# A change to a kernel

A Trainium2 kernel in raw Bass. Each change is traced through the code before it is run; then its result is given, and at the end why.

## The inputs

From the reference program:

~~~python
D_MODEL = 2048
BATCH = 1
SEQ = 512
DEPTH = 1
ATTN_HEADS = 8
ATTN_QK_DIM = 64
ATTN_V_DIM = 2 * ATTN_QK_DIM
ATTN_QK_WIDTH = ATTN_HEADS * 2 * ATTN_QK_DIM
ATTN_WIDTH = ATTN_HEADS * ATTN_V_DIM
Q_BLOCK = 128
MLSTM_HEADS = 4
MLSTM_QK_DIM = 128
MLSTM_V_DIM = 256
MLSTM_QK_WIDTH = MLSTM_HEADS * MLSTM_QK_DIM
MLSTM_WIDTH = MLSTM_HEADS * MLSTM_V_DIM
CONV_WIDTH = 4
CHUNK = 64
N_MEM = 256
CROSS_HEADS = 4
CROSS_HEAD_DIM = 128
CROSS_WIDTH = CROSS_HEADS * CROSS_HEAD_DIM
D_FF = 4 * D_MODEL
EPS = 1e-6
IN_WIDTHS = (ATTN_QK_WIDTH, ATTN_QK_WIDTH, ATTN_WIDTH, 2 * MLSTM_QK_WIDTH, MLSTM_WIDTH, MLSTM_WIDTH, MLSTM_HEADS, MLSTM_HEADS, D_MODEL, D_MODEL)
IN_WIDTH = sum(IN_WIDTHS)
kernel_name = "hybrid_diffattn_mlstm_gated_block"
_drawn_inputs = setup_inputs
def setup_inputs(seed: int = 0) -> dict:
    key = jax.random.key(seed)
    ks = iter(jax.random.split(key, 40))
    f32 = jnp.float32
    def normal(shape, scale):
        return jax.random.normal(next(ks), shape, f32) * scale
    def gain(shape):
        return 1.0 + normal(shape, 0.02)
    L = DEPTH
    return {
        "x": normal((BATCH, SEQ, D_MODEL), 1.0),
        "mem": normal((BATCH, N_MEM, D_MODEL), 1.0),
        "norm_mix": gain((L, D_MODEL)),
        "w_in": normal((L, D_MODEL, IN_WIDTH), D_MODEL ** -0.5),
        "b_igate": normal((L, MLSTM_HEADS), 0.1),
        "b_fgate": jnp.broadcast_to(jnp.linspace(3.0, 6.0, MLSTM_HEADS, dtype=f32), (L, MLSTM_HEADS)) + normal((L, MLSTM_HEADS), 0.1),
        "conv_w": normal((L, CONV_WIDTH, 2 * MLSTM_QK_WIDTH), CONV_WIDTH ** -0.5),
        "conv_b": normal((L, 2 * MLSTM_QK_WIDTH), 0.02),
        "lam_q1": normal((L, ATTN_QK_DIM), 0.1),
        "lam_k1": normal((L, ATTN_QK_DIM), 0.1),
        "lam_q2": normal((L, ATTN_QK_DIM), 0.1),
        "lam_k2": normal((L, ATTN_QK_DIM), 0.1),
        "attn_norm": gain((L, ATTN_V_DIM)),
        "mlstm_norm": gain((L, MLSTM_WIDTH)),
        "w_attn_br": normal((L, ATTN_WIDTH, D_MODEL), ATTN_WIDTH ** -0.5),
        "w_mlstm_br": normal((L, MLSTM_WIDTH, D_MODEL), MLSTM_WIDTH ** -0.5),
        "w_out": normal((L, D_MODEL, D_MODEL), D_MODEL ** -0.5),
        "norm_cross": gain((L, D_MODEL)),
        "norm_mem": gain((L, D_MODEL)),
        "w_cq": normal((L, D_MODEL, CROSS_WIDTH), D_MODEL ** -0.5),
        "w_ckv": normal((L, D_MODEL, 2 * CROSS_WIDTH), D_MODEL ** -0.5),
        "w_co": normal((L, CROSS_WIDTH, D_MODEL), CROSS_WIDTH ** -0.5),
        "norm_mlp": gain((L, D_MODEL)),
        "w_up": normal((L, D_MODEL, D_FF), D_MODEL ** -0.5),
        "w_down": normal((L, D_FF, D_MODEL), D_FF ** -0.5),
        "norm_final": gain((D_MODEL,)),
    }
def setup_inputs(seed=0):
    import zlib
    import numpy as np
    out = dict(_drawn_inputs(seed))
    spreads = {}
    factors = {'norm_mix': 3.127,
     'b_igate': 64.0,
     'conv_b': 8.0,
     'lam_k1': 8.0,
     'lam_q2': 8.0,
     'attn_norm': 7.312,
     'mlstm_norm': 8.0,
     'norm_cross': 8.0,
     'norm_mem': 8.0,
     'norm_mlp': 9.848,
     'norm_final': 7.45}
    for name, (base, spread) in spreads.items():
        noise = np.random.default_rng([zlib.crc32(name.encode()), seed]).standard_normal(out[name].shape)
        drawn = base * np.exp(spread * noise) if base else spread * noise
        out[name] = __import__('jax').numpy.asarray(drawn.astype(out[name].dtype))
    for name, factor in factors.items():
        out[name] = (out[name] * factor).astype(out[name].dtype)
    return out
~~~

## The kernel

This version passes the check below. Parts that the changes do not touch are left out, as marked.

~~~python
import math
from contextlib import ExitStack
import numpy as np
import concourse.bass as bass
from concourse import mybir
F32 = mybir.dt.float32
F32R = mybir.dt.float32r
ACT = mybir.ActivationFunctionType
ALU = mybir.AluOpType
AX = mybir.AxisListType.X
P = 128
SEQ = 512
D = 2048
NT = SEQ // P
KD = D // P
MEM = 256
MT = MEM // P
HEADS = 8
QK = 64
MH = 4
MV = 256
CH = 4
CONV = 4
D_FF = 4 * D
EPS = 1e-6
# ... lines 26 to 34 stand in the diff
G_CKV, G_QK, G_V, G_GATE, G_MO, G_MQK, G_MV = 0, 8, 24, 32, 64, 72, 80
# ... lines 36 to 43 stand in the diff
    return 3 * blk - (2 if blk >= 2 else 0)
class Steps:
    def __init__(self, eng, sem):
        self.eng, self.sem, self.n, self.turn = eng, sem, 0, 0
    def __call__(self, ins):
# ... lines 49 to 51 left out
def hybrid_layer(nc, x, mem, norm_mix, w_in, b_igate, b_fgate, conv_w, conv_b, lam_q1, lam_k1, lam_q2, lam_k2,
                 attn_norm, mlstm_norm, w_attn_br, w_mlstm_br, w_out, norm_cross, norm_mem, w_cq, w_ckv, w_co,
                 norm_mlp, w_up, w_down, norm_final, out):
    ds = bass.ds
    KB = 1024
    NG = NT * MH
    def at(name, offset, shape, dt=F32):
        return nc.alloc_sbuf_tensor_at(name, shape, dt, offset=int(offset))
# ... lines 60 to 74 left out
    turn_mark = const("turn_mark", [P, 1])
# ... lines 76 to 82 left out
    prob_scale = const("prob_scale", [P, 1])
# ... lines 84 to 91 left out
    x_sums = const("x_sums", [P, NT, 4])
    c_sum, c_var, c_rs, c_scale, c_neg, m_sum, m_var, m_inv, f_sum, f_var, f_rs = (
# ... lines 94 to 97 left out
    RAW = cursor[0]
    V_MIX, V_MEM, V_CROSS, V_MLP, V_TAP, V_CB, V_ATT, V_ML, N_VEC = 0, 16, 32, 48, 64, 96, 104, 105, 113
    raw = [at(f"raw{s}", RAW + s * 8 * KB, [P, GR, BLK]) for s in range(4)]
    whi = [at(f"whi{s}", RAW + (32 + 8 * s) * KB, [P, GR, BLK], F32R) for s in range(2)]
    wlo = [at(f"wlo{s}", RAW + (48 + 8 * s) * KB, [P, GR, BLK], F32R) for s in range(2)]
    A = RAW + 64 * KB
    act_hi = at("act_hi", A, [P, KD, SEQ], F32R)
    act_lo = at("act_lo", A + 32 * KB, [P, KD, SEQ], F32R)
    x_junk = [at(f"x_junk{t}", A + t * 8 * KB, [P, D]) for t in range(NT)]
    mem_junk = [at(f"mem_junk{t}", A + (32 + t * 8) * KB, [P, D]) for t in range(MT)]
    vec_rows = at("vec_rows", A + 48 * KB, [P, P])
    hmT = at("hmT", A, [P, KD // 2, SEQ])
    moT = at("moT", A + 16 * KB, [P, KD // 2, SEQ])
    y1T = at("y1T", A + 32 * KB, [P, KD, SEQ])
    R = A + 64 * KB
    memT_hi = at("memT_hi", R, [P, KD, MEM], F32R)
# ... lines 114 to 121 stand in the diff
    R2 = R + 32 * KB
    xs = at("xs", R2, [P, NT, D])
# ... lines 124 to 137 left out
    S = R2 + 32 * KB + 256
    mem_sb = at("mem_sb", S + 4 * KB, [P, MT, D])
    junk = at("junk", S, [P, SEQ])
# ... lines 141 to 155 left out
    state = at("state", M0 + 3648, [P, MH, MV + 1])
    ysum = [at(f"ysum{b}", M0 + 2 * b * KB, [P, SEQ]) for b in range(2)]
# ... lines 158 to 168 stand in the diff
    gates_dram = nc.dram_tensor("gates_scratch", [10, P, 4 * SEQ], F32).ap()
    sem = nc.alloc_semaphore
    vec_loaded, lam_loaded, if_loaded, fin_loaded = (
        sem(n) for n in ("vec_loaded", "lam_loaded", "if_loaded", "fin_loaded"))
    mo_loaded = [sem(f"mo_loaded{a}") for a in range(2)]
    x_again = [sem(f"x_again{j}") for j in range(4)]
    x_loaded = [sem(f"x_loaded{t}") for t in range(NT)]
    m_loaded = [sem(f"m_loaded{t}") for t in range(MT)]
    raw_loaded = [sem(f"raw_loaded{s}") for s in range(4)]
    gate_loaded = [sem(f"gate_loaded{b}") for b in range(2)]
    gate_stored, out_stored = sem("gate_stored"), sem("out_stored")
    hi_ready, lo_ready, granule_used, bank_full = (sem(n) for n in ("hi_ready", "lo_ready", "granule_used", "bank_full"))
    bank_free = [sem(f"bank_free{m}") for m in range(4)]
    dve_step, act_step, pool_step = sem("dve_step"), sem("act_step"), sem("pool_step")
    pool_const, vec_full, vec_ready, mem_ss, mem_rs, rs_diag_ok, rs_row_full, rs_row_ok, memT_full, memT_hi_ok, memT_lo_ok = (
        sem(n) for n in ("pool_const", "vec_full", "vec_ready", "mem_ss", "mem_rs", "rs_diag_ok", "rs_row_full",
                         "rs_row_ok", "memT_full", "memT_hi_ok", "memT_lo_ok"))
    x_ss, x_rs, x_scaled, xT_full, xT_hi_ok, xT_lo_ok = (
        sem(n) for n in ("x_ss", "x_rs", "x_scaled", "xT_full", "xT_hi_ok", "xT_lo_ok"))
    lam_dots, lam_exp, lam_val, lam_full, neg_lam_ok = (
        sem(n) for n in ("lam_dots", "lam_exp", "lam_val", "lam_full", "neg_lam_ok"))
    qk_hi_ok, qk_ready, scores_full, max_ready, probs_ready, mix_ready, mixT_full, mixT_ready = (
        sem(n) for n in ("qk_hi_ok", "qk_ready", "scores_full", "max_ready", "probs_ready", "mix_ready", "mixT_full", "mixT_ready"))
    att_full, att_ms, att_rs, att_scaled, attT_full, att_hi, att_lo = (
        sem(n) for n in ("att_full", "att_ms", "att_rs", "att_scaled", "attT_full", "att_hi", "att_lo"))
    wif_hi_ok, wif_lo_ok, if_full, ifT_ready, if_cols_full, abs_ready, soft_ready, logf_ready, cum_full, u_ready, uT_full, cm_ready, cm_full = (
        sem(n) for n in ("wif_hi_ok", "wif_lo_ok", "if_full", "ifT_ready", "if_cols_full", "abs_ready", "soft_ready", "logf_ready", "cum_full",
                         "u_ready", "uT_full", "cm_ready", "cm_full"))
    pack_ready, weight_ready, conv_first, silu_exp, mqk_ready, vaug_ones = (
        sem(n) for n in ("pack_ready", "weight_ready", "conv_first", "silu_exp", "mqk_ready", "vaug_ones"))
    diag_ready, dqk_full, masked_ready, e_ready, w_ready, n_full, c_full, c_ready = (
        sem(n) for n in ("diag_ready", "dqk_full", "masked_ready", "e_ready", "w_ready", "n_full", "c_full", "c_ready"))
    inter_ready, den_ready, h_sq, h_rs_ok, h_ready, hT_full, hm_ready, hm_hi, hm_lo = (
        sem(n) for n in ("inter_ready", "den_ready", "h_sq", "h_rs_ok", "h_ready", "hT_full", "hm_ready", "hm_hi", "hm_lo"))
    ys_ready, y_hi, y_lo, x1_sq, c_stat, c_rs_ok, x1T_full, x1T_hi, x1T_lo = (
        sem(n) for n in ("ys_ready", "y_hi", "y_lo", "x1_sq", "c_stat", "c_rs_ok", "x1T_full", "x1T_hi", "x1T_lo"))
# ... lines 205 to 213 stand in the diff
        else:
            eng.wait_ge(granule_used, turn * per + (n_last + 1))
    def freed(blk, m, turn=0):
# ... lines 217 to 222 stand in the diff
    def rows(w):
        return w[0].rearrange("(k p) n -> p k n", p=P)
    w_in_v, w_abr_v, w_mbr_v, w_out_v = rows(w_in), rows(w_attn_br), rows(w_mlstm_br), rows(w_out)
    w_cq_v, w_ckv_v, w_co_v, w_up_v, w_down_v = rows(w_cq), rows(w_ckv), rows(w_co), rows(w_up), rows(w_down)
    def cols(k, n=P):
        return slice(k * n, (k + 1) * n)
# ... lines 229 to 231 left out
    def _(sp):
        def load(n, slot, src, turn=0, per=0):
            if n >= 4:
                sp.wait_ge(lo_ready, turn * per + (n - 3))
            sp.dma_start(raw[slot][:], src).then_inc(raw_loaded[slot], 16)
        for t in range(MT):
            sp.dma_start(mem_sb[:, t, :], mem_v[:, t, :]).then_inc(m_loaded[t], 16)
        for first, count, src in ((V_MIX, 16, norm_mix), (V_MEM, 16, norm_mem), (V_CROSS, 16, norm_cross),
                                  (V_MLP, 16, norm_mlp), (V_CB, 8, conv_b), (V_ATT, 1, attn_norm), (V_ML, 8, mlstm_norm)):
# ... lines 241 to 296 left out
        for g in range(2, 4):
            load(G_OUT + g, g, w_out_v[:, GR * g:GR * g + GR, 0:BLK])
            residual(g)
        wide_blocks(w_out_v, G_OUT, 0, 1, 4)
        for g in range(4):
# ... lines 302 to 321 stand in the diff
    def _(pool):
        step = Steps(pool, pool_step)
# ... lines 324 to 350 left out
        def inv_rms_loop(turns, sums, eps, var, out_ap, ready, done):
            base = step.n
            with pool.Fori(0, turns) as i:
                step.turn = i
                pool.wait_ge(ready, i + 1)
                step(nc.gpsimd.tensor_tensor(var[:], sums[:], eps[:], ALU.add))
                nc.gpsimd.tensor_tensor(out_ap[:], var[:], half_neg[:, 0:1], ALU.pow).then_inc(done, 1)
            step.turn, step.n = 0, base + turns
        inv_rms_loop(HEADS * NT, o_ms, eps_att, o_var, o_rs, att_ms, att_rs)
# ... lines 360 to 367 stand in the diff
        step = Steps(act, act_step)
        def split(n, turn=0, per=0):
            act.wait_ge(raw_loaded[n % 4], turn * (per * 4) + (n // 4 + 1) * 16)
            if n >= 2:
                act.wait_ge(granule_used, turn * per + (n - 1))
            nc.scalar.activation(whi[n % 2][:], raw[n % 4][:], ACT.Copy).then_inc(hi_ready, 1)
        def evac(blk, m, n_last, dst, src, turn=0, last_bank=3):
# ... lines 375 to 414 left out
        def score_operands_hi(h, first=False):
# ... lines 416 to 430 left out
        score_operands_hi(0, first=True)
# ... lines 432 to 441 left out
        def attention_head(h, first=False, last=False):
# ... lines 443 to 467 left out
        attention_head(0, first=True)
# ... lines 469 to 550 left out
        def squares(blk, m, j, done, before, turn=0):
            act.wait_ge(bank_free[m], freed(blk, m, turn))
            if before is not None:
                act.wait_ge(done, before)
            nc.scalar.activation(junk[:], xs[:, m, cols(j, BLK)], ACT.Square, accum_out=x_sums[:, m, j:j + 1]).then_inc(done, 1)
# ... lines 556 to 574 left out
        def cross_exponentials(h):
# ... lines 576 to 578 left out
            for t in range(NT):
                nc.scalar.activation(cprob[h % 2][:, t, :], score_bank(h, t // 2)[:, cols(t % 2, MEM)], ACT.Exp,
                                     bias=c_nm[:, h % 2, t:t + 1], scale=c_scale[:, t:t + 1],
                                     accum_out=c_den[:, h % 2, t:t + 1]).then_inc(cexp_ready, 1)
        cross_exponentials(0)
        evac(B_CQ, 3, G_CQ + 3, cqT[:, 3, :], acc[3][:])
        for h in range(CH):
# ... lines 586 to 589 left out
            if h + 2 < CH:
                cross_exponentials(h + 2)
            act.wait_ge(co_full, h + 1)
# ... lines 593 to 634 stand in the diff
        def split(n, turn=0, per=0):
            dve.wait_ge(hi_ready, turn * per + (n + 1))
            nc.vector.tensor_tensor(wlo[n % 2][:], raw[n % 4][:], whi[n % 2][:].bitcast(F32), ALU.subtract).then_inc(lo_ready, 1)
        def transposed_lo(k, hi_ok, bank, dst, hi, gain, done):
# ... lines 639 to 716 left out
        def attention_head(h, last=False):
# ... lines 718 to 749 left out
        step.n = base + HEADS * steps_per_head
# ... lines 751 to 990 left out
        for h in range(CH):
# ... lines 992 to 997 left out
            if h + 1 < CH:
                cross_normalize(h + 1)
# ... lines 1000 to 1007 stand in the diff
                wait_bank(dve, B_CO + j, m, G_CO + j)
                nc.vector.tensor_tensor(xs[:, m, cols(j, BLK)], acc[m][:], xs[:, m, cols(j, BLK)], ALU.add).then_inc(bank_free[m], 1)
        def mlp_scale():
            dve.wait_ge(x2_sq, 16)
# ... lines 1012 to 1075 stand in the diff
                    tile_input=None):
            hooks = hooks or {}
            for g in range(granules):
                for piece in hooks.get((g, 0), ()):
                    piece()
# ... lines 1081 to 1084 left out
                slot = (n + g) % 2
                for m in range(banks):
                    if g == 0 and blk + m > 0 and uses_before(blk, m) > 0:
                        pe.wait_ge(bank_free[m], turn * blk_per + uses_before(blk, m))
                    for k in range(GR):
# ... lines 1090 to 1092 left out
                        first, last = g == 0 and k == 0, g == granules - 1 and k == GR - 1
# ... lines 1094 to 1103 left out
        def features(a_hi, a_lo):
            return lambda m, k, s, i: (whi[s][:, i, cols(m)], wlo[s][:, i, cols(m)], a_hi[:, k, :], a_lo[:, k, :])
        def tokens(a_hi, a_lo):
            return lambda m, k, s, i: (a_hi[:, k, cols(m)], a_lo[:, k, cols(m)], whi[s][:, i, :], wlo[s][:, i, :])
# ... lines 1108 to 1117 left out
            def piece():
                if k == 3:
                    pe.wait_ge(vec_ready, 1)
                if k >= 4:
                    pe.wait_ge(memT_hi_ok, k - 3)
                    pe.wait_ge(memT_lo_ok, k - 3)
                transposes(mem_sb, MT, k, memT_full)
# ... lines 1125 to 1136 left out
        hooks = {(k // 4 - 2, k % 4 + 1): [memory_tile(k)] for k in range(8, KD)}
        hooks[2, 1] = [memory_scales]
        product(B_CKV, G_CKV, 4, features(memT_hi, memT_lo), width=MEM, inputs=memory_input, hooks=hooks)
        def mixer_input(k):
            def piece():
                pe.wait_ge(x_scaled, NT)
                if k == 0:
                    pe.wait_ge(rs_row_ok, 1)
                if k >= 4:
                    pe.wait_ge(xT_hi_ok, k - 3)
                    pe.wait_ge(xT_lo_ok, k - 3)
                transposes(xs, NT, k, xT_full)
# ... lines 1149 to 1174 left out
                def piece():
                    pe.wait_ge(mix_ready, h * NT + (g + 1))
                    for t in range(g + 1):
                        ins = nc.tensor.transpose(aux[2][:, cols(t)], wmix[:, cols(t)], ident[:])
                    ins.then_inc(mixT_full, 1)
                return piece
            def values(g):
                def piece():
                    pe.wait_ge(mixT_ready, h * NT + (g + 1))
                    for t in range(g + 1):
                        ins = nc.tensor.matmul(aux[3][:, 0:P], wmixT[:, cols(t)], av[:, t, ds(h * P, P)],
                                               start=t == 0, stop=t == g)
                    ins.then_inc(att_full, 1)
                return piece
            def output_transpose(g):
                def piece():
                    pe.wait_ge(att_scaled, h * NT + (g + 1))
                    nc.tensor.transpose(aux[3][:, P:2 * P], o_sb[:], ident[:]).then_inc(attT_full, 1)
# ... lines 1193 to 1234 left out
            def piece():
                pe.wait_ge(diag_ready, u + 1)
                if u >= 2:
                    pe.wait_ge(hm_ready, 2 * (u - 1))
                q, k = mqkT[:, h, cols(c)], mqkT[:, MH + h, cols(c)]
                nc.tensor.matmul(aux[0][:, 0:P], ones[:], diag[:], start=True, stop=True)
                nc.tensor.matmul(aux[0][:, P:2 * P], k, q, start=True, stop=True)
                nc.tensor.transpose(aux[0][:, 2 * P:3 * P], k, ident[:]).then_inc(dqk_full, 1)
# ... lines 1243 to 1261 left out
            def piece():
                pe.wait_ge(h_ready, u + 1)
                pe.wait_ge(w_ready, min(u + 2, NG))
                nc.tensor.transpose(aux[0][:, 3 * P:4 * P], num[:, 0:P], ident[:])
                nc.tensor.transpose(aux[3][:, 3 * P:4 * P], num[:, P:2 * P], ident[:]).then_inc(hT_full, 1)
# ... lines 1267 to 1278 left out
        def waits(hi, lo, turn=0, per=0):
            def inputs(g):
                pe.wait_ge(hi, turn * per + GR * (g + 1))
                pe.wait_ge(lo, turn * per + GR * (g + 1))
            return inputs
# ... lines 1284 to 1289 left out
            def piece():
                for m in range(4):
                    pe.wait_ge(bank_free[m], freed(blk + k // 4, m))
                if k >= 4:
                    pe.wait_ge(hi, k - 3)
                    pe.wait_ge(lo, k - 3)
                transposes(xs, NT, k, full)
# ... lines 1297 to 1314 left out
        hooks = {(k // 4 - 2, k % 4 + 1): [x1_tile(k)] for k in range(8, KD)}
        hooks[3, 2] = [lambda: cross_scores(0)]
        hooks[3, 4] = [lambda: cross_scores(1)]
        product(B_CQ, G_CQ, 4, features(act_hi, act_lo), inputs=waits(x1T_hi, x1T_lo), hooks=hooks)
        for h in range(CH):
            for half in range(MT):
                pe.wait_ge(cprob_ready, NT * (h + 1))
                for t in range(NT):
                    ins = nc.tensor.transpose(aux[2 + half][:, cols(t)], cprob[h % 2][:, t, cols(half)], ident[:])
# ... lines 1324 to 1332 left out
        def x2_tile(k):
            return residual_transposes(k, B_CO, x2T_full, x2T_hi, x2T_lo)
        def x2_tiles(j):
            return {(0, 2): [x2_tile(4 * j)], (0, 3): [x2_tile(4 * j + 1)], (0, 4): [x2_tile(4 * j + 2), x2_tile(4 * j + 3)]}
        def head_output(m, h):
            if m == 0:
                pe.wait_ge(co_lo, h + 1)
        pe.wait_ge(cexp_ready, NT * CH)
# ... lines 1341 to 1356 stand in the diff
        "norm_mlp", "w_up", "w_down", "norm_final"]
def kernel(**inputs):
# ... lines 1359 to 1370 left out
~~~

## The check

Each version is built for the chip and then run in the instruction-level simulator with its race detector on. The run must end, and the outputs must be finite and agree with the reference within bounds. A version can fail by a data race, a semaphore race, a deadlock, NaN or inf, wrong values, a read of memory that it has not written, or a refusal by the build. The simulator fills memory that was never written with NaN and refuses most reads of bytes that still belong to an earlier tile.

## Change 1, to the kernel above

~~~diff
--- before.py
+++ after.py
@@ -26,9 +26,9 @@
 LAM_INIT = 0.8 - 0.6 * math.exp(-0.3 * 0)
 BLK = 512
 GR = 4
-FF_CHUNK = 1024
-FF_TILES = FF_CHUNK // P
-N_FF = D_FF // FF_CHUNK
+FF_CHUNK = 512
+FF_ROUNDS = 7
+BR_TILES = 8
 MASKED = -1.0e30
 C_Q, C_V, C_MQK, C_MV, C_MO = 0, 2048, 3072, 4096, 5120
 C_IF, C_GATES = 6144, 6152
@@ -36,8 +36,17 @@
 G_ABR, G_MBR, G_OUT, G_CQ, G_CO, G_FF = 88, 96, 104, 120, 124, 128
 B_CKV, B_QK, B_V, B_GATE, B_MO, B_MQK, B_MV = 0, 2, 6, 8, 16, 18, 20
 B_ABR, B_MBR, B_OUT, B_CQ, B_CO, B_FF = 22, 26, 30, 34, 35, 39
-FF_GR = 2 * 4 + 4 * 2
-FF_BLK = 6
+PRODUCTS = ("P1", "P2", "P6", "P7", "P5", "P4", "P3")
+WITH_UP = ("P1", "U", "P2", "P6", "U", "P7", "P5", "U", "P4", "P3", "U")
+LAND = {"P1": (0, 0), "P2": (0, 0), "P6": (1, 0), "P7": (1, 1), "P5": (1, 1), "P4": (1, 0), "P3": (0, 1)}
+FRESH = ("P1", "P2", "P7")
+RING = 4
+U_FIRST = 12
+PER_ROUND = 44
+def set_first(s, last=False):
+    return U_FIRST + (11 * s if not last or s < 2 else 22 + 7 * (s - 2))
+def set_units(s, last=False):
+    return PRODUCTS if last and s else WITH_UP
 def uses_before(blk, m):
     return blk - (1 if m >= 2 and blk >= 2 else 0)
 def fulls_before(blk):
@@ -114,8 +123,8 @@
     memT_lo = at("memT_lo", R + 16 * KB, [P, KD, MEM], F32R)
     akT = at("akT", R, [P, HEADS, SEQ])
     av = at("av", R + 16 * KB, [P, NT, HEADS * P])
-    br_hi = at("br_hi", R, [P, FF_TILES, SEQ], F32R)
-    br_lo = at("br_lo", R + 16 * KB, [P, FF_TILES, SEQ], F32R)
+    br_hi = at("br_hi", R, [P, BR_TILES, SEQ], F32R)
+    br_lo = at("br_lo", R + 16 * KB, [P, BR_TILES, SEQ], F32R)
     coT_hi = at("coT_hi", R, [P, CH, SEQ], F32R)
     coT_lo = at("coT_lo", R + 8 * KB, [P, CH, SEQ], F32R)
     cprob = [at(f"cprob{b}", R + (16 + 4 * b) * KB, [P, NT, MEM]) for b in range(2)]
@@ -158,11 +167,18 @@
     cqT = at("cqT", S + 2 * KB, [P, CH, SEQ])
     probT = [at("probT0", S + 10 * KB, [P, SEQ]), at("probT1", R + 24 * KB, [P, SEQ])]
     relu_t = [at(f"relu_t{b}", S + (2 + 2 * b) * KB, [P, SEQ]) for b in range(2)]
-    sq_t = [at(f"sq_t{b}", S + (6 + 2 * b) * KB, [P, SEQ]) for b in range(2)]
+    fhi = [at(f"fhi{s}", RAW + (32 + 4 * s) * KB, [P, 2, BLK], F32R) for s in range(RING)]
+    flo = [at(f"flo{s}", RAW + (48 + 4 * s) * KB, [P, 2, BLK], F32R) for s in range(RING)]
+    wide = [at(f"wide{s}", RAW + s * 8 * KB, [P, 2, 2 * BLK]) for s in range(4)]
+    sides = {n: (at(f"{n}_hi", R + 4 * i * KB, [P, 2, 2 * P], F32R), at(f"{n}_lo", R + (4 * i + 2) * KB, [P, 2, 2 * P], F32R))
+             for i, n in enumerate(PRODUCTS)}
+    t2 = at("t2", R + 28 * KB, [P, 2, BLK])
+    s1, s2 = (at(f"s{i + 1}", S + (6 + 2 * i) * KB, [P, 2, 2 * P]) for i in range(2))
+    hid = at("hid", S + 14 * KB, [P, 4, SEQ])
     CK = S + 14 * KB
     ckT = at("ckT", CK, [P, CH, MEM])
     cv = at("cv", CK + 4 * KB, [P, MT, CH * P])
-    gain_f = at("gain_f", S + 10 * KB, [P, D])
+    gain_f = at("gain_f", A, [P, D])
     assert 3648 + MH * (MV + 1) * 4 <= 9 * KB
     acc = [nc.alloc_psum_tensor(f"acc{m}", [P, BLK], F32) for m in range(4)]
     aux = [nc.alloc_psum_tensor(f"aux{m}", [P, BLK], F32) for m in range(4)]
@@ -205,9 +221,11 @@
     cs_full, cmax_ready, cexp_ready, cprob_ready, cT_full, cT_act, cT_dve, co_full, co_hi, co_lo = (
         sem(n) for n in ("cs_full", "cmax_ready", "cexp_ready", "cprob_ready", "cT_full", "cT_act", "cT_dve",
                          "co_full", "co_hi", "co_lo"))
-    x2_sq, x2T_full, x2T_hi, x2T_lo, relu_ready, hid_hi, hid_lo, x3_sq, f_stat, f_rs_ok, out_ready = (
-        sem(n) for n in ("x2_sq", "x2T_full", "x2T_hi", "x2T_lo", "relu_ready", "hid_hi", "hid_lo", "x3_sq",
-                         "f_stat", "f_rs_ok", "out_ready"))
+    x2_sq, x2T_full, x2T_hi, x2T_lo, x3_sq, f_stat, f_rs_ok, out_ready = (
+        sem(n) for n in ("x2_sq", "x2T_full", "x2T_hi", "x2T_lo", "x3_sq", "f_stat", "f_rs_ok", "out_ready"))
+    unit_hi, unit_lo, unit_used, up_full, up_read, hid_ready, sum_ready, side_hi, side_lo, mix_w_ready, pair_free = (
+        sem(n) for n in ("unit_hi", "unit_lo", "unit_used", "up_full", "up_read", "hid_ready", "sum_ready", "side_hi",
+                         "side_lo", "mix_w_ready", "pair_free"))
     def wait_bank(eng, blk, m, n_last, turn=0, per=4, last_bank=3):
         if m < last_bank:
             eng.wait_ge(bank_full, turn * 3 + (fulls_before(blk) + m + 1))
@@ -217,6 +235,19 @@
         return turn + (uses_before(blk, m) + 1)
     def score_bank(h, half):
         return (acc if h % 2 else aux)[half]
+    def bank_pair(s, name):
+        return (aux[0:2], aux[2:4])[(7 * s + PRODUCTS.index(name)) % 2]
+    def side(name):
+        t, k = {"P1": (0, 0), "P2": (0, 1), "P7": (1, 0), "P4": (1, 1)}[name]
+        return hid[:, 2 * k:2 * k + 2, 2 * t * P:2 * (t + 1) * P]
+    def quarter(s, name):
+        slot, c = {"P1": (2, 0), "P5": (2, 0), "P7": (2, 1), "P2": (3, 0), "P4": (3, 0), "P3": (3, 1)}[name]
+        return wide[slot][:, :, cols(c, BLK)]
+    def four_back(s, pos, last=False):
+        units = set_units(s, last)
+        if pos >= 4:
+            return s, units[pos - 4]
+        return s - 1, set_units(s - 1, last)[pos - 4] if s else WITH_UP[pos - 4]
     x_v = x[0].rearrange("(t p) d -> p t d", p=P)
     mem_v = mem[0].rearrange("(t p) d -> p t d", p=P)
     out_v = out[0].rearrange("(t p) d -> p t d", p=P)
@@ -302,20 +333,45 @@
             load(G_CQ + g, g, w_cq_v[:, GR * g:GR * g + GR, :])
         for j in range(4):
             load(G_CO + j, j, w_co_v[:, :, cols(j, BLK)])
-        sp.wait_ge(co_lo, CH)
+        def load_up(slot, c, part, g):
+            q = 2 * part + g
+            sp.dma_start(raw[slot][:], w_up_v[:, GR * q:GR * q + GR, ds(c * FF_CHUNK, BLK)]).then_inc(raw_loaded[slot], 16)
+        def load_down(slot, c, k, s):
+            sp.dma_start(wide[slot][:], w_down_v[:, ds(c * 4 + 2 * k, 2), cols(s % 2, 2 * BLK)]).then_inc(raw_loaded[slot], 16)
+        for slot in range(2):
+            sp.wait_ge(lo_ready, G_FF - 3 + slot)
+            load_up(slot, 0, 0, slot)
+        for slot in range(2):
+            sp.wait_ge(lo_ready, G_FF - 1 + slot)
+            load_up(2 + slot, 0, 1, slot)
+        for slot in range(2):
+            sp.wait_ge(unit_lo, 2 * slot + 2)
+            load_up(slot, 1, 0, slot)
+        def down_round(t, last=False):
+            for s in range(4):
+                at_ = set_first(s - 1, last) if s else set_first(0) - 11
+                n = len(set_units(s - 1, last)) if s else 11
+                with_up = not last or s == 0
+                c, half = 2 * t + s // 2, s + 3
+                sp.wait_ge(unit_lo, t * PER_ROUND + (at_ + n - 4))
+                load_down(2, c, 0, s)
+                if with_up:
+                    sp.wait_ge(unit_lo, t * PER_ROUND + (at_ + n - 2))
+                    load_up(0, 2 * t + half // 2, half % 2, 0)
+                sp.wait_ge(unit_lo, t * PER_ROUND + (at_ + n - (1 if n == 11 else 0)))
+                load_down(3, c, 1, s)
+                if with_up:
+                    sp.wait_ge(unit_lo, t * PER_ROUND + (at_ + n))
+                    load_up(1, 2 * t + half // 2, half % 2, 1)
+        down_round(0)
+        with sp.Fori(1, FF_ROUNDS) as t:
+            down_round(t)
+        down_round(FF_ROUNDS, last=True)
+        sp.wait_ge(unit_used, FF_ROUNDS * PER_ROUND + set_first(1))
         sp.dma_start(gain_f[:], norm_final.partition_broadcast(P)).then_inc(fin_loaded, 16)
-        with sp.Fori(0, N_FF) as i:
-            for j in range(2):
-                for g in range(4):
-                    load(G_FF + 4 * j + g, g, w_up_v[:, GR * g:GR * g + GR, ds(i * FF_CHUNK + BLK * j, BLK)],
-                         turn=i, per=FF_GR)
-            for j in range(4):
-                for g in range(2):
-                    load(G_FF + 8 + 2 * j + g, (2 * j + g) % 4,
-                         w_down_v[:, ds(i * FF_TILES + GR * g, GR), cols(j, BLK)], turn=i, per=FF_GR)
-        for t in range(NT):
+        for i, t in enumerate((2, 3, 0, 1)):
             for half in range(2):
-                sp.wait_ge(out_ready, 2 * t + half + 1)
+                sp.wait_ge(out_ready, 2 * i + half + 1)
                 sp.dma_start(out_v[:, t, cols(half, D // 2)], xs[:, t, cols(half, D // 2)]).then_inc(out_stored, 16)
         sp.wait_ge(out_stored, 2 * NT * 16)
     @block.gpsimd
@@ -360,8 +416,8 @@
         inv_rms_loop(NG, h_ms, eps_ml, h_var, h_rs, h_sq, h_rs_ok)
         pool.wait_ge(c_stat, 1)
         inv_rms(c_rs[:], c_var[:], c_sum[:], D, c_rs_ok)
-        for t in range(NT):
-            pool.wait_ge(f_stat, t + 1)
+        for i, t in enumerate((2, 3, 0, 1)):
+            pool.wait_ge(f_stat, i + 1)
             inv_rms(f_rs[:, t:t + 1], f_var[:, t:t + 1], f_sum[:, t:t + 1], D, f_rs_ok)
     @block.scalar
     def _(act):
@@ -593,42 +649,100 @@
             nc.scalar.activation(coT_hi[:, h, :], acc[2 + h % 2][:], ACT.Copy).then_inc(co_hi, 1)
         def mlp_input_hi(k):
             transposed_hi(k, x2T_full, aux[k % 4][:], act_hi[:, k, :], V_MLP, x2T_hi)
+        def unit_split_hi(n, src, t=0):
+            if n >= RING or not isinstance(t, int) or t:
+                act.wait_ge(unit_used, t * PER_ROUND + (n - RING + 1))
+            nc.scalar.activation(fhi[n % RING][:], src, ACT.Copy).then_inc(unit_hi, 1)
+        def up_hi(n, slot, loads, t=0):
+            act.wait_ge(raw_loaded[slot], t * 64 + (512 + 16 * loads))
+            unit_split_hi(n, raw[slot][:, 2 * (n % 2):2 * (n % 2) + 2, :], t)
         for j in range(4):
-            split(G_CO + j + 1)
+            if j < 3:
+                split(G_CO + j + 1)
+            else:
+                act.wait_ge(granule_used, G_FF - 1)
+                up_hi(0, 0, 1)
+                up_hi(1, 0, 1)
             for m in range(4):
                 if j:
                     mlp_input_hi(4 * (j - 1) + m)
                 if m:
                     squares(B_CO + j, m - 1, j, x2_sq, 4 * j + m - 1 or None)
             squares(B_CO + j, 3, j, x2_sq, 4 * j + 3)
-        def hidden_hi(i, k):
-            act.wait_ge(bank_free[k % 4], freed(B_FF + k // 4, k % 4, i * FF_BLK))
-            nc.scalar.activation(br_hi[:, k, :], sq_t[k % 2][:], ACT.Copy).then_inc(hid_hi, 1)
-        def ff_chunk(i, first=False, last=False):
-            for j in range(2):
-                for g in range(4):
-                    split(G_FF + 4 * j + g + 1, i, FF_GR)
-                    if first and (j, g) == (0, 0):
-                        for k in range(12, KD):
-                            mlp_input_hi(k)
-                for k in range(4 * j, 4 * j + 4):
-                    wait_bank(act, B_FF + j, k % 4, G_FF + 4 * j + 3, i * FF_BLK) if k % 4 < 3 else \
-                        act.wait_ge(granule_used, i * FF_GR + (G_FF + 4 * j + 4))
-                    nc.scalar.activation(relu_t[k % 2][:], acc[k % 4][:], ACT.Relu).then_inc(relu_ready, 1)
-                    if k % 4:
-                        hidden_hi(i, k - 1)
-                hidden_hi(i, 4 * j + 3)
-            for j in range(4):
-                for g in range(2):
-                    if not (last and (j, g) == (3, 1)):
-                        split(G_FF + 8 + 2 * j + g + 1, i, FF_GR)
-                for m in range(4):
-                    k = 4 * j + m
-                    squares(B_FF + 2 + j, m, j, x3_sq, None if first and k == 0 else i * 16 + k, i * FF_BLK)
-        ff_chunk(0, first=True)
-        with act.Fori(1, N_FF - 1) as i:
-            ff_chunk(i)
-        ff_chunk(N_FF - 1, last=True)
+        def hidden(c, n, t=0):
+            if not isinstance(c, int) or c:
+                act.wait_ge(side_lo, c * 7)
+            for m in range(5):
+                if m < 4:
+                    if m < 3:
+                        act.wait_ge(up_full, c * 3 + (m + 1))
+                    else:
+                        act.wait_ge(unit_used, t * PER_ROUND + (n + 1))
+                    if m >= 2 or not isinstance(c, int) or c:
+                        act.wait_ge(hid_ready, c * 4 + max(m - 1, 0))
+                    nc.scalar.activation(relu_t[m % 2][:], acc[m][:], ACT.Relu).then_inc(up_read, 1)
+                if m:
+                    act.wait_ge(up_read, c * 4 + m)
+                    nc.scalar.activation(hid[:, m - 1, :], relu_t[(m - 1) % 2][:], ACT.Square).then_inc(hid_ready, 1)
+        def side_split_hi(name, c):
+            if name == "P1":
+                act.wait_ge(hid_ready, c * 4 + 4)
+            elif name in ("P6", "P7", "P5", "P3"):
+                act.wait_ge(sum_ready, c * 4 + {"P6": 2, "P7": 3, "P5": 1, "P3": 4}[name])
+            src = s2[:] if name == "P6" else s1[:] if name == "P5" else side("P2" if name == "P3" else name)
+            nc.scalar.activation(sides[name][0][:], src, ACT.Copy).then_inc(side_hi, 1)
+        act.wait_ge(granule_used, G_FF)
+        up_hi(2, 1, 1)
+        up_hi(3, 1, 1)
+        for k in range(12, KD):
+            mlp_input_hi(k)
+        for n in range(4, 8):
+            up_hi(n, 2 + (n - 4) // 2, 33 - 32)
+        for n in range(8, 11):
+            up_hi(n, (n - 8) // 2, 2)
+        hidden(0, 7)
+        up_hi(11, 1, 2)
+        for name in PRODUCTS[0:5]:
+            side_split_hi(name, 0)
+        def down_set(t, s, last=False):
+            first, units, c = set_first(s, last), set_units(s, last), 2 * t + s // 2
+            up = 0
+            for pos, name in enumerate(units):
+                n = first + pos
+                if s % 2 and pos == 3:
+                    hidden(c + 1, first - 1, t)
+                if name == "U":
+                    up_hi(n, up // 2, 3 + s, t)
+                    up += 1
+                elif name in ("P1", "P2", "P3"):
+                    act.wait_ge(raw_loaded[2 if name == "P1" else 3], t * 64 + (512 + 16 * (2 + s)))
+                    unit_split_hi(n, quarter(s, name), t)
+                else:
+                    act.wait_ge(mix_w_ready, t * 16 + (4 * s + {"P5": 1, "P6": 2, "P7": 3, "P4": 4}[name]))
+                    unit_split_hi(n, t2[:] if name == "P6" else quarter(s, name), t)
+                of, done = four_back(s, pos, last)
+                if of % 2 and done != "U" and not (last and of == 3):
+                    side_split_hi(done, 2 * t + (of + 1) // 2)
+        def down_round(t, last=False):
+            for s in range(4):
+                down_set(t, s, last)
+        down_round(0)
+        with act.Fori(1, FF_ROUNDS) as t:
+            down_round(t)
+        down_round(FF_ROUNDS, last=True)
+        def final_squares(m, j, n):
+            if n:
+                act.wait_ge(x3_sq, n)
+            nc.scalar.activation(junk[:], xs[:, m, cols(j, BLK)], ACT.Square, accum_out=x_sums[:, m, j:j + 1]).then_inc(x3_sq, 1)
+        landed = 2 + 28 * FF_ROUNDS
+        act.wait_ge(pair_free, landed + 21)
+        for n in range(8):
+            final_squares(n // 2, n % 2, n)
+        for products, pieces in ((2, ((0, 2), (1, 2))), (6, ((2, 2), (2, 3), (3, 2), (3, 3))), (7, ((0, 3), (1, 3)))):
+            act.wait_ge(pair_free, landed + 21 + products)
+            for m, j in pieces:
+                n += 1
+                final_squares(m, j, n)
     @block.vector
     def _(dve):
         step = Steps(dve, dve_step)
@@ -1000,8 +1114,17 @@
         cross_output_lo(CH - 1)
         def mlp_input_lo(k):
             transposed_lo(k, x2T_hi, aux[k % 4][:], act_lo[:, k, :], act_hi[:, k, :], V_MLP, x2T_lo)
+        def unit_split_lo(n, src, t=0):
+            dve.wait_ge(unit_hi, t * PER_ROUND + (n + 1))
+            nc.vector.tensor_tensor(flo[n % RING][:], src, fhi[n % RING][:].bitcast(F32), ALU.subtract).then_inc(unit_lo, 1)
+        def up_lo(n, slot, t=0):
+            unit_split_lo(n, raw[slot][:, 2 * (n % 2):2 * (n % 2) + 2, :], t)
         for j in range(4):
-            split(G_CO + j + 1)
+            if j < 3:
+                split(G_CO + j + 1)
+            else:
+                up_lo(0, 0)
+                up_lo(1, 0)
             for m in range(4):
                 if j:
                     mlp_input_lo(4 * (j - 1) + m)
@@ -1012,64 +1135,153 @@
             step(nc.vector.reduce_sum(m_sum[:], x_sums[:], AX))
             step(nc.vector.tensor_scalar(m_var[:], m_sum[:], 1.0 / D, EPS, ALU.mult, ALU.add))
             step(nc.vector.reciprocal(m_inv[:], m_var[:]))
-        def hidden_lo(i, k):
-            dve.wait_ge(hid_hi, i * FF_TILES + (k + 1))
-            nc.vector.tensor_tensor(br_lo[:, k, :], sq_t[k % 2][:], br_hi[:, k, :].bitcast(F32), ALU.subtract).then_inc(hid_lo, 1)
-        def ff_chunk(i, first=False, last=False):
-            for j in range(2):
-                for g in range(4):
-                    split(G_FF + 4 * j + g + 1, i, FF_GR)
-                    if first and (j, g) == (0, 0):
-                        for k in range(12, KD):
-                            mlp_input_lo(k)
-                        mlp_scale()
-                for k in range(4 * j, 4 * j + 4):
-                    if k >= 2:
-                        dve.wait_ge(hid_lo, i * FF_TILES + (k - 1))
-                    dve.wait_ge(relu_ready, i * FF_TILES + (k + 1))
-                    nc.vector.tensor_tensor(sq_t[k % 2][:], relu_t[k % 2][:], acc[k % 4][:], ALU.mult).then_inc(bank_free[k % 4], 1)
-                    if k % 4:
-                        hidden_lo(i, k - 1)
-                hidden_lo(i, 4 * j + 3)
-            for j in range(4):
-                for g in range(2):
-                    if not (last and (j, g) == (3, 1)):
-                        split(G_FF + 8 + 2 * j + g + 1, i, FF_GR)
-                for m in range(4):
-                    if m < 3:
-                        wait_bank(dve, B_FF + 2 + j, m, 0, i * FF_BLK)
-                    else:
-                        dve.wait_ge(granule_used, i * FF_GR + (G_FF + 8 + 2 * j + 2))
-                    nc.vector.scalar_tensor_tensor(out=xs[:, m, cols(j, BLK)], in0=acc[m][:], scalar=m_inv[:, m:m + 1],
-                                                   in1=xs[:, m, cols(j, BLK)], op0=ALU.mult, op1=ALU.add).then_inc(bank_free[m], 1)
-                    if last and j == 3:
-                        if m:
-                            final_scale(m - 1)
-                        final_sum(m)
-                if last and j == 0:
-                    dve.wait_ge(fin_loaded, 16)
-                if last and j < 3:
-                    for m in range(4):
-                        final_gain(m, j)
-        def final_gain(m, j):
-            dve.wait_ge(x3_sq, (N_FF - 1) * 16 + 4 * j + m + 1)
-            ins = nc.vector.tensor_tensor(xs[:, m, cols(j, BLK)], xs[:, m, cols(j, BLK)], gain_f[:, cols(j, BLK)], ALU.mult)
-            if j == 3:
-                step(ins)
-        def final_sum(m):
-            dve.wait_ge(x3_sq, (N_FF - 1) * 16 + 12 + m + 1)
+        def side_sum(name, c):
+            n = c * 4 + {"S1": 0, "S2": 1, "S3": 2, "S4": 3}[name]
+            if name == "S1":
+                dve.wait_ge(hid_ready, c * 4 + 4)
+                if not isinstance(c, int) or c:
+                    dve.wait_ge(side_lo, c * 7)
+                ins = nc.vector.tensor_tensor(s1[:], side("P7"), side("P4"), ALU.add)
+            else:
+                dve.wait_ge(sum_ready, n)
+                if name == "S2":
+                    ins = nc.vector.tensor_tensor(s2[:], s1[:], side("P1"), ALU.subtract)
+                elif name == "S3":
+                    ins = nc.vector.tensor_tensor(side("P7"), side("P1"), side("P7"), ALU.subtract)
+                else:
+                    dve.wait_ge(side_lo, c * 7 + 2)
+                    ins = nc.vector.tensor_tensor(side("P2"), side("P2"), s2[:], ALU.subtract)
+            ins.then_inc(sum_ready, 1)
+        def side_split_lo(name, c):
+            dve.wait_ge(side_hi, c * 7 + (PRODUCTS.index(name) + 1))
+            src = s2[:] if name == "P6" else s1[:] if name == "P5" else side("P2" if name == "P3" else name)
+            nc.vector.tensor_tensor(sides[name][1][:], src, sides[name][0][:].bitcast(F32), ALU.subtract).then_inc(side_lo, 1)
+        def mixed_weights(name, s, t, first, units):
+            n = 4 * s + {"T1": 0, "T2": 1, "T3": 2, "T4": 3}[name]
+            if name == "T1":
+                dve.wait_ge(unit_lo, t * PER_ROUND + (first + 1))
+                ins = nc.vector.tensor_tensor(quarter(s, "P5"), quarter(s, "P7"), quarter(s, "P1"), ALU.subtract)
+            elif name == "T2":
+                dve.wait_ge(raw_loaded[3], t * 64 + (512 + 16 * (2 + s)))
+                dve.wait_ge(mix_w_ready, t * 16 + n)
+                ins = nc.vector.tensor_tensor(t2[:], quarter(s, "P3"), quarter(s, "P5"), ALU.subtract)
+            elif name == "T3":
+                ins = nc.vector.tensor_tensor(quarter(s, "P7"), quarter(s, "P3"), quarter(s, "P7"), ALU.subtract)
+            else:
+                dve.wait_ge(unit_lo, t * PER_ROUND + (first + units.index("P2") + 1))
+                dve.wait_ge(mix_w_ready, t * 16 + n)
+                ins = nc.vector.tensor_tensor(quarter(s, "P4"), quarter(s, "P2"), t2[:], ALU.subtract)
+            ins.then_inc(mix_w_ready, 1)
+        def land(name, n, s, t):
+            half, side_ = LAND[name]
+            k = 7 * s + PRODUCTS.index(name)
+            dve.wait_ge(unit_used, t * PER_ROUND + (n + 1))
+            dve.wait_ge(pair_free, t * 28 + (k + 2))
+            for i, bank in enumerate(bank_pair(s, name)):
+                m, j = 2 * half + i, 2 * (s % 2) + side_
+                ins = nc.vector.scalar_tensor_tensor(out=xs[:, m, cols(j, BLK)], in0=bank[:], scalar=m_inv[:, m:m + 1],
+                                                     in1=xs[:, m, cols(j, BLK)], op0=ALU.mult, op1=ALU.add)
+            ins.then_inc(pair_free, 1)
+        up_lo(2, 1)
+        up_lo(3, 1)
+        for k in range(12, KD):
+            mlp_input_lo(k)
+        mlp_scale()
+        nc.vector.memset(turn_mark[:], 0.0).then_inc(pair_free, 1)
+        nc.vector.memset(prob_scale[:], 0.0).then_inc(pair_free, 1)
+        for n in range(4, 8):
+            up_lo(n, 2 + (n - 4) // 2)
+        for n in range(8, 12):
+            up_lo(n, (n - 8) // 2)
+        side_sum("S1", 0)
+        side_split_lo("P1", 0)
+        side_sum("S2", 0)
+        side_sum("S3", 0)
+        side_split_lo("P2", 0)
+        side_sum("S4", 0)
+        side_split_lo("P6", 0)
+        side_split_lo("P7", 0)
+        def down_set(t, s, first_round=False, last=False):
+            first, units, c = set_first(s, last), set_units(s, last), 2 * t + s // 2
+            n_next = len(units)
+            up = 0
+            for pos, name in enumerate(units):
+                n = first + pos
+                of, done = four_back(s, pos, last)
+                if done != "U" and not (first_round and of < 0):
+                    land(done, n - 4, of, t)
+                if pos == 1:
+                    mixed_weights("T1", s, t, first, units)
+                if pos == 2:
+                    mixed_weights("T2", s, t, first, units)
+                if pos == 3:
+                    mixed_weights("T3", s, t, first, units)
+                if pos == 4:
+                    mixed_weights("T4", s, t, first, units)
+                if name == "U":
+                    up_lo(n, up // 2, t)
+                    up += 1
+                else:
+                    unit_split_lo(n, t2[:] if name == "P6" else quarter(s, name), t)
+                if s % 2 == 0 and not (last and s):
+                    if pos == 0:
+                        side_split_lo("P5", c)
+                    if pos == 2:
+                        side_split_lo("P4", c)
+                    if pos == 3:
+                        side_split_lo("P3", c)
+                if s % 2 and not last:
+                    if pos == 5:
+                        side_split_lo("P1", c + 1)
+                        side_sum("S1", c + 1)
+                        side_sum("S2", c + 1)
+                    if pos == 6:
+                        side_sum("S3", c + 1)
+                    if pos == 7:
+                        side_split_lo("P2", c + 1)
+                    if pos == 8:
+                        side_sum("S4", c + 1)
+                        side_split_lo("P6", c + 1)
+                    if pos == 10:
+                        side_split_lo("P7", c + 1)
+                if last and s == 1:
+                    if pos == 5:
+                        side_sum("S1", c + 1)
+                        side_split_lo("P1", c + 1)
+                        side_sum("S2", c + 1)
+                    if pos == 6:
+                        side_sum("S3", c + 1)
+                        side_split_lo("P2", c + 1)
+                if last and s == 2:
+                    if pos == 0:
+                        side_sum("S4", c)
+                        side_split_lo("P6", c)
+                    if pos in (1, 2, 3, 4):
+                        side_split_lo(PRODUCTS[pos + 2], c)
+        def down_round(t, first_round=False, last=False):
+            for s in range(4):
+                down_set(t, s, first_round, last)
+        down_round(0, first_round=True)
+        with dve.Fori(1, FF_ROUNDS) as t:
+            down_round(t)
+        down_round(FF_ROUNDS, last=True)
+        def final_gain(m, half):
+            part = xs[:, m, cols(half, D // 2)]
+            return nc.vector.tensor_tensor(part, part, gain_f[:, cols(half, D // 2)], ALU.mult)
+        dve.wait_ge(fin_loaded, 16)
+        dve.wait_ge(x3_sq, 8)
+        for m, name in enumerate(("P7", "P5", "P4", "P3")):
+            land(name, set_first(3, True) + 3 + m, 3, FF_ROUNDS)
+            final_gain(m, 0)
+        for i, (m, n) in enumerate(((2, 12), (3, 14), (0, 15), (1, 16))):
+            dve.wait_ge(x3_sq, n)
             nc.vector.reduce_sum(f_sum[:, m:m + 1], x_sums[:, m, :], AX).then_inc(f_stat, 1)
-            final_gain(m, 3)
-        def final_scale(m):
-            dve.wait_ge(f_rs_ok, m + 1)
+            step(final_gain(m, 1))
+        for i, m in enumerate((2, 3, 0, 1)):
+            dve.wait_ge(f_rs_ok, i + 1)
             for half in range(2):
                 piece = xs[:, m, cols(half, D // 2)]
                 nc.vector.tensor_scalar(piece, piece, f_rs[:, m:m + 1], None, ALU.mult).then_inc(out_ready, 1)
-        ff_chunk(0, first=True)
-        with dve.Fori(1, N_FF - 1) as i:
-            ff_chunk(i)
-        ff_chunk(N_FF - 1, last=True)
-        final_scale(NT - 1)
     @block.tensor
     def _(pe):
         def product(blk, n, granules, operands, turn=0, blk_per=1, n_per=0, banks=4, width=BLK, hooks=None, inputs=None,
@@ -1341,16 +1553,62 @@
         for j in range(4):
             hooks = x2_tiles(j - 1) if j else {}
             product(B_CO + j, G_CO + j, 1, tokens(coT_hi, coT_lo), hooks=hooks, tile_input=None if j else head_output)
-        def ff_chunk(i, first=False):
-            for j in range(2):
-                product(B_FF + j, G_FF + 4 * j, 4, features(act_hi, act_lo), turn=i, blk_per=FF_BLK, n_per=FF_GR,
-                        inputs=waits(x2T_hi, x2T_lo), hooks=x2_tiles(3) if first and j == 0 else {})
-            for j in range(4):
-                product(B_FF + 2 + j, G_FF + 8 + 2 * j, 2, tokens(br_hi, br_lo), turn=i, blk_per=FF_BLK, n_per=FF_GR,
-                        inputs=waits(hid_hi, hid_lo, i, FF_TILES))
-        ff_chunk(0, first=True)
-        with pe.Fori(1, N_FF) as i:
-            ff_chunk(i)
+        def up_unit(n, u, c, t=0, hooks=None):
+            pe.wait_ge(unit_lo, t * PER_ROUND + (n + 1))
+            s = n % RING
+            for m in range(4):
+                if u == 0:
+                    if isinstance(c, int) and c == 0:
+                        pe.wait_ge(bank_free[m], freed(B_CO + 3, m))
+                    else:
+                        pe.wait_ge(up_read, c * 4 + (m - 3))
+                for i in range(2):
+                    k = 2 * u + i
+                    if isinstance(c, int) and c == 0 and m == 0:
+                        pe.wait_ge(x2T_lo, k + 1)
+                    nc.tensor.matmul(acc[m][:], fhi[s][:, i, cols(m)], act_hi[:, k, :], start=k == 0, stop=False)
+                    nc.tensor.matmul(acc[m][:], fhi[s][:, i, cols(m)], act_lo[:, k, :], start=False, stop=False)
+                    ins = nc.tensor.matmul(acc[m][:], flo[s][:, i, cols(m)], act_hi[:, k, :], start=False, stop=k == KD - 1)
+                if m == 3:
+                    ins.then_inc(unit_used, 1)
+                elif u == 7:
+                    ins.then_inc(up_full, 1)
+                for piece in (hooks or {}).get(m, ()):
+                    piece()
+        def down_unit(name, n, s, c, t):
+            pe.wait_ge(unit_lo, t * PER_ROUND + (n + 1))
+            if s % 2 == 0:
+                pe.wait_ge(side_lo, c * 7 + (PRODUCTS.index(name) + 1))
+            pe.wait_ge(pair_free, t * 28 + (7 * s + PRODUCTS.index(name) + 1))
+            a_hi, a_lo = sides[name]
+            r = n % RING
+            for m, bank in enumerate(bank_pair(s, name)):
+                for i in range(2):
+                    nc.tensor.matmul(bank[:], a_hi[:, i, cols(m)], fhi[r][:, i, :], start=i == 0 and name in FRESH, stop=False,
+                                     skip_group_check=True)
+                    nc.tensor.matmul(bank[:], a_hi[:, i, cols(m)], flo[r][:, i, :], start=False, stop=False,
+                                     skip_group_check=True)
+                    ins = nc.tensor.matmul(bank[:], a_lo[:, i, cols(m)], fhi[r][:, i, :], start=False, stop=i == 1,
+                                           skip_group_check=True)
+            ins.then_inc(unit_used, 1)
+        def down_round(t, last=False):
+            for s in range(4):
+                first, c, half, up = set_first(s, last), 2 * t + s // 2, s + 3, 0
+                for pos, name in enumerate(set_units(s, last)):
+                    if name == "U":
+                        up_unit(first + pos, 4 * (half % 2) + up, 2 * t + half // 2, t)
+                        up += 1
+                    else:
+                        down_unit(name, first + pos, s, c, t)
+        up_unit(0, 0, 0, hooks={1: [x2_tile(12)], 2: [x2_tile(13)], 3: [x2_tile(14), x2_tile(15)]})
+        for u in range(1, 8):
+            up_unit(u, u, 0)
+        for u in range(4):
+            up_unit(8 + u, u, 1)
+        down_round(0)
+        with pe.Fori(1, FF_ROUNDS) as t:
+            down_round(t)
+        down_round(FF_ROUNDS, last=True)
     ctx.close()
 _INS = ["x", "mem", "norm_mix", "w_in", "b_igate", "b_fgate", "conv_w", "conv_b", "lam_q1", "lam_k1", "lam_q2", "lam_k2",
         "attn_norm", "mlstm_norm", "w_attn_br", "w_mlstm_br", "w_out", "norm_cross", "norm_mem", "w_cq", "w_ckv", "w_co",
~~~

### Trace

1. The diff in order.
- Constants: FF_CHUNK 512, FF_ROUNDS 7, PRODUCTS (7), WITH_UP (11), LAND, FRESH, RING 4, U_FIRST 12, PER_ROUND 44, `set_first`, `set_units`.
- Buffers: `br_*` sized by BR_TILES. New `fhi`/`flo` (RAW+32, +48), `wide` over `raw`, `sides` and `t2` in R, `s1`/`s2`/`hid` in S, `gain_f` at A.
- Semaphores: `unit_hi/lo/used`, `up_full/read`, `hid_ready`, `sum_ready`, `side_hi/lo`, `mix_w_ready`, `pair_free`.
- Helpers: `bank_pair` (aux), `side`, `quarter`, `four_back`.
- SP: `load_up`, `load_down`, rounds 0, 1..6, 7; output order 2,3,0,1. Pool: the same order for `f_stat`.
- ACT, DVE and PE: the feed-forward part is rewritten with seven-product down projections and interleaved up units.

2. Is the seven-product algebra right? The sums are S1=A21+A22, S2=S1-A11, S3=A11-A21, S4=A12-S2. The weights are T1=B12-B11, T2=B22-T1, T3=B22-B12, and B21-T2, which is the usual T4 negated. One aux pair holds P1, then +P6, +P5, +P3; the other holds P2, then fresh P7, then +P4. LAND gives C11=P1+P2, C21=(P1+P6)+(P7+P4), C22=P7+(P1+P6+P5), C12=P1+P6+P5+P3. All four are correct.

3. Does a fresh start destroy a live sum? `start=i == 0 and name in FRESH` clears has_written over the whole bank, as the Trainium skill's PSUM page states. Each pair is one group in two separate banks. PE waits `pair_free >= 28t + 7s + index + 1`: P6 needs 3, which is two memsets plus P1's landing; P7 needs 4, so P2 has landed. The PE write and the DVE read of one pair are ordered.

4. Entry into the ring. fhi0 and fhi1 lie on whi[0], last used by granule 126; `act.wait_ge(granule_used, G_FF - 1)` (127) covers that. fhi2 and fhi3 wait for 128. raw slot 0 last held granule 124, and SP waits `lo_ready` 125. Its first new load gives raw_loaded[0]=528, matching 512+16. Units 0..11 make U_FIRST=12. Space: `hid` is 8 KiB at S+14, `s1`/`s2` fill S+6..S+10, the sides fill R..R+28 and `t2` fills R+28..R+32, so none of the new buffers overlap.

5. Rounds 0 and 3. Set 0 begins at 12 and has 11 units; sets 1..3 begin at 23, 34, 45; the next round begins at 56=12+44. SP reloads slot 2 after `unit_lo >= at_ + n - 4`, which is at_+7. P5, the last reader of wide[2], is index 6 in WITH_UP, so this is closed. Slot 3 waits at_+10, and P3 is index 9: closed.
`hidden(c+1, first-1)` in set 1 waits for unit 22, the last up unit of chunk 1. PE's unit 24 waits `up_read >= 5`, and ACT delivers it at position 3 without needing unit 24. `side_lo >= 7` protects `hid`. New sides for a product are split four units after its use, behind `unit_used >= n-3`. No cycle shows in these rounds.

6. Do up units take the right K tiles? ACT reads `raw[slot][:, 2 * (n % 2):...]`; PE uses `k = 2 * u + i`. In set 0, U units are n=13,16,19,22, so n%2 is 1,0,1,0 while `up` is 0,1,2,3. Unit 13 takes raw tiles 2,3 but PE multiplies them with activation tiles 8,9 (u=4), whose weights are raw tiles 0,1. Set 1 has 24,27,30,33, giving 0,1,0,1, which is right. Sets 0 and 2 are swapped: wrong hidden values, finite, and visible only in the final comparison.

7. Last round, t=7, base 308. `set_units(1, True)` is PRODUCTS, 7 units, since `last and s` is true. Set 0 has local units 12..22, set 1 has 23..29. Set 2 should start at 30, but `set_first(2, True)` is 12+22+0=34. ACT's first split there waits `unit_used >= 308+31`, and PE has raised it only to 308+30. PE waits `unit_lo >= 308+35` while DVE has raised it to 308+30; DVE waits for `unit_hi`. All three stop for good, so deadlock is certain if the run gets there.

8. Is anything met before that stop? SP at s=2 in the last round has `at_ = set_first(1, True)` = 23 and n = 7. Its wait for slot 2 is `unit_lo >= 308 + (23 + 7 - 4)` = 308+26, after which `load_down(2, c, 0, s)` rewrites wide[2]. Local units below 26 are P1 (23), P2 (24) and P6 (25). P7 (26) and P5 (27) also come from wide[2]: `quarter` maps P7 to (2,1) and P5 to (2,0).

9. Does another line hold that DMA back? SP's earlier waits in this round are `unit_lo` 308+19, 308+22 and lower ones, all met. `raw_loaded[2]` guards readers of the new data, not old reads. After unit 25's lo split, DVE at position 3 still runs T3, `quarter(s, "P7")` minus in place, then the P7 and P5 subtractions; ACT reads both quarters for the hi copies. None of these is ordered against the DMA. The DMA is released by exactly the split that precedes T3 on DVE, and it lasts about 2 microseconds or more, so the accesses overlap. The 11-unit offset was safe because P5 sits at index 6 there; with seven units P5 is index 4 and at_+5 would be needed, against at_+3 here. This is a real data race on wide[2].

10. Can DVE and ACT reach units 26 and 27 before the deadlock? Unit 26 needs `unit_used` 308+23 and `mix_w_ready` for T3. Both arrive, since the set's first units have no blocked dependence. The stop in step 7 is at unit 34, several units later.

11. Remaining places. `gain_f` at A waits for unit 22 of round 7, the last reader of act_hi/act_lo: closed. The last landings use `set_first(3, True)` = 41, so they repeat the offset of step 7. The initial memsets of `turn_mark` and `prob_scale` follow `mlp_input_lo(15)` on DVE; their earlier accesses are in left-out lines.

12. Ranking. Wrong hidden values (step 6) would show only at the end. The deadlock (step 7) is certain but lies after unit 29. The unordered reload of wide[2] (steps 8 and 9) comes at unit 26 on every schedule, so the race detector should report it first. Forecast: a data race, with the deadlock as the main alternative.

Verdict before the run: it fails with a data race (chance of passing: 2 in 100).

### Result

The version failed with a data race.

~~~text
RaceCondition: Single-core race (core 0)
WRITE(wide2_196) without proper synchronization with prior op WRITE(wide2_196) which is DVE instruction #2117, but this WRITE is only synchronized with DVE instructions through #2116. The current op is SDMA packets on HWDGE queue of SP (qSPDynamicHW) engines 0,1,2,3,4,5,6,7,8,9,10,11,12,13,14,15 (#311 on engine 0).
Prior Instruction I-5528 : DVE TensorTensor out=[dt.float32@wide2_196_set+512:[[2048, 128], [1024, 2], [1, 512]]] in=[dt.float32@wide3_197_set+512:[[2048, 128], [1024, 2], [1, 512]], dt.float32@wide2_196_set+512:[[2048, 128], [1024, 2], [1, 512]]] op=AluOpType.subtract  update:S[mix_w_ready]++1
Current Instruction I-891 :  SP DMACopy wait:S[unit_lo]>=334 out=[dt.float32@wide2_196_set:[[2048, 128], [1024, 2], [1, 1024]]] in=[dt.float32@in_w_down_set+15728640:[[2048, 128], [262144, 2], [1, 1024]]] queue=qSPDynamicHW mode=Copy oob_is_err=True cce_op=AluOpType.bypass single_packet=False ant_dge_precooked=True  update:S[raw_loaded2]+=16
~~~

## Trying a fix

Steps 8 and 9: SP's `S[unit_lo]>=334` is 308+26, while DVE #2117 is T3 on `wide2_196`. P5 ends the reads, so 308+28 is needed. The patch also mends steps 6 and 7, and ACT's final `hidden(16, ...)`, which would await `up_full` 49 of 48.

~~~diff
--- before.py
+++ after.py
@@ -45,5 +45,5 @@
 PER_ROUND = 44
 def set_first(s, last=False):
-    return U_FIRST + (11 * s if not last or s < 2 else 22 + 7 * (s - 2))
+    return U_FIRST + (11 * s if not last or s < 2 else 18 + 7 * (s - 2))
 def set_units(s, last=False):
     return PRODUCTS if last and s else WITH_UP
@@ -354,5 +354,5 @@
                 with_up = not last or s == 0
                 c, half = 2 * t + s // 2, s + 3
-                sp.wait_ge(unit_lo, t * PER_ROUND + (at_ + n - 4))
+                sp.wait_ge(unit_lo, t * PER_ROUND + (at_ + n - (4 if n == 11 else 2)))
                 load_down(2, c, 0, s)
                 if with_up:
@@ -654,7 +654,8 @@
                 act.wait_ge(unit_used, t * PER_ROUND + (n - RING + 1))
             nc.scalar.activation(fhi[n % RING][:], src, ACT.Copy).then_inc(unit_hi, 1)
-        def up_hi(n, slot, loads, t=0):
+        def up_hi(n, slot, loads, t=0, u=None):
+            k = 2 * ((n if u is None else u) % 2)
             act.wait_ge(raw_loaded[slot], t * 64 + (512 + 16 * loads))
-            unit_split_hi(n, raw[slot][:, 2 * (n % 2):2 * (n % 2) + 2, :], t)
+            unit_split_hi(n, raw[slot][:, k:k + 2, :], t)
         for j in range(4):
             if j < 3:
@@ -710,8 +711,8 @@
             for pos, name in enumerate(units):
                 n = first + pos
-                if s % 2 and pos == 3:
+                if s % 2 and pos == 3 and not (last and s == 3):
                     hidden(c + 1, first - 1, t)
                 if name == "U":
-                    up_hi(n, up // 2, 3 + s, t)
+                    up_hi(n, up // 2, 3 + s, t, up)
                     up += 1
                 elif name in ("P1", "P2", "P3"):
@@ -1118,6 +1119,7 @@
             dve.wait_ge(unit_hi, t * PER_ROUND + (n + 1))
             nc.vector.tensor_tensor(flo[n % RING][:], src, fhi[n % RING][:].bitcast(F32), ALU.subtract).then_inc(unit_lo, 1)
-        def up_lo(n, slot, t=0):
-            unit_split_lo(n, raw[slot][:, 2 * (n % 2):2 * (n % 2) + 2, :], t)
+        def up_lo(n, slot, t=0, u=None):
+            k = 2 * ((n if u is None else u) % 2)
+            unit_split_lo(n, raw[slot][:, k:k + 2, :], t)
         for j in range(4):
             if j < 3:
@@ -1220,5 +1222,5 @@
                     mixed_weights("T4", s, t, first, units)
                 if name == "U":
-                    up_lo(n, up // 2, t)
+                    up_lo(n, up // 2, t, up)
                     up += 1
                 else:
~~~

After a seven-unit set SP waits for P5's low split, which follows T3 and both engines' reads of `wide[2]`. The last sets start at 12, 23, 30 and 37 and end at 44, and no seventeenth chunk is awaited. Both splits take the tile pair PE multiplies. SP's later release precedes its slot 3 wait, so it adds no cycle. The risk left is the final section, which the race hid and which rests partly on left-out helpers. Chance of passing: 85 in 100.

The patched version passed the check.

The patched version passed, so the race and every stop behind it are gone; it was not run on a chip. The patch cures the fault. It gives up only part of the overlap of the `wide[2]` reloads for sets 2 and 3 of the last round, released two units later; no product or up unit is lost. No run tested alone the hunks for `set_first`, the tile pairs and `hidden`; the code alone supports each.

## Why change 1 failed

A semaphore orders only what precedes its increment, so a reload's wait must cover the slot's last use in the set in use. The rule comes from the code's counts. Before the change, `load` waited on `lo_ready` for the low split of the granule four back, which follows the high split of the same granule. A chip would be exposed too, since nothing holds the DMA from weights still to be read.

The trace in hindsight. The forecast was right, and steps 8 and 9 decided it.

Step 7 has false details. One is "DVE waits for `unit_hi`". DVE would stop earlier, in `land`, on `unit_used` >= 308+31. PE would also stop earlier, before unit 28 (P4): it waits `pair_free` >= 7*28+13, which needs the landing of P7 in that same `land`. So `unit_used` would reach 308+28 and not 308+30, and PE would never come to the wait for `unit_lo` >= 308+35. Steps 10 and 12 place the stop at unit 34, after unit 29; that holds for ACT and DVE, but not for PE. The deadlock stands by the code, not run alone; the patched version starts set 2 at 12+18 = 30. Step 6's swapped halves are likewise real by the code; the patched version takes the pair from `up`.

The trace missed another hang: in the last round, set 3, ACT's call of `hidden(c + 1, ...)` with c=15, which the patched version skips.

Step 11 left the memsets' earlier accesses open, on left-out lines.

To carry over. When a peeled last round drops units from a repeated sequence, check that each buffer-reload wait still covers that buffer's last use in the shorter sequence, in-place updates included. Recheck the first-unit offsets and any work that belongs to a following chunk.
